# Hybrid layer: windowed attention, depthwise convolution, layer normalisation, routed experts

A Trainium2 kernel in raw Bass, and a series of changes to it. Each change is traced through the code, then its result is given.

The kernel runs one layer over 2048 prompt tokens and 8 sample tokens, with one instruction queue per engine and explicit semaphores for all ordering between them. After a projection phase over 17 tiles, a loop of 19 steps (`STEPS = NT + 3`) projects queries, keys and values and computes attention tile by tile. In that same loop the depthwise convolution runs as 16 chunks: the sync queue loads a chunk of `toe` into one of two halves, the tensor engine multiplies it with the gathered windows in `ug` into the PSUM tensor `M1`, and the scalar engine copies `M1` into `conv_sb`. `toe_in0` and `toe_in1` count loads, `pe_cv` counts multiplied chunks and `cv_ev` counts copied chunks. `conv_sb` is then stored to `conv_dram`, `w_out` is loaded into the columns of `big` that become free, and the output projection, the router and the experts follow.

## The inputs

The reference program's inputs, by name, type and shape:

~~~text
x_prompt: float32 [1, 2048, 1024]
x_sample: float32 [8, 1, 1024]
cache_k: float32 [1, 8, 128, 2, 64]
cache_v: float32 [1, 8, 128, 2, 64]
state_conv: float32 [1, 8, 30, 512]
w_in: float32 [1, 1024, 1792]
b_in: float32 [1, 1792]
sinks: float32 [1, 8]
conv_w: float32 [1, 31, 512]
conv_b: float32 [1, 512]
ln_conv_g: float32 [1, 512]
ln_conv_b: float32 [1, 512]
w_out: float32 [1, 1024, 1024]
b_out: float32 [1, 1024]
ln1_g: float32 [1, 1024]
ln1_b: float32 [1, 1024]
w_router_group: float32 [1, 1024, 4]
w_router_expert: float32 [1, 1024, 4, 8]
w1: float32 [1, 32, 1024, 256]
w3: float32 [1, 32, 1024, 256]
w2: float32 [1, 32, 256, 1024]
ln2_g: float32 [1, 1024]
ln2_b: float32 [1, 1024]
~~~

## The kernel

This version passes the check below. Parts that the changes do not touch are left out, as marked.

~~~python
from contextlib import ExitStack
import numpy as np
import concourse.bass as bass
from concourse import mybir
F32 = mybir.dt.float32
I32 = mybir.dt.int32
U32 = mybir.dt.uint32
ALU = mybir.AluOpType
ACT = mybir.ActivationFunctionType
AX = mybir.AxisListType.X
P = 128
D = 1024
SEQ = 2048
DEC = 8
HEADS, KVH, HD = 8, 2, 64
G = HEADS // KVH
HALF = HD // 2
AD = HEADS * HD
KVD = KVH * HD
WIN = 128
CH = D - AD
TAPS = 31
IN = AD + 2 * KVD + 2 * CH
NG, EPG = 4, 8
NE = NG * EPG
FF = 256
EPS = 1e-5
ALPHA = 2.0 ** 0.25
SCALE = HD ** -0.5
NEG = -1e30
PAST = 16384
QKV = AD + 2 * KVD
KD = D // P
CC = CH // P
NT = SEQ // P
TOK = SEQ + DEC
PAIRS = 2 * TOK
NB = (PAIRS + NE * (P - 1)) // P
RING = 3
WR = 4
WCOLS = 2 * KD * FF + 2 * D
WINS = SEQ // 32
SPAN = 32 + TAPS - 1
CHUNKS = 16
MAXC = -(-TOK // P)
NBT = 64
assert NB <= NBT
UN = 6
CAP = MAXC * P
# ... lines 50 to 55 left out
NCONST = _n
def constants():
    c = np.zeros((P, NCONST), np.float32)
    def put(name, value):
        a, b = _c[name]
        c[:, a:b] = value
# ... lines 62 to 81 left out
def empty_slots():
    return np.stack([TOK + np.arange(NE * CAP) % P, np.zeros(NE * CAP)], 1).astype(np.float32)
def laid_out(inputs):
# ... lines 85 to 102 left out
    got["cw"] = per_channel.reshape(TAPS + 3, CC, P).transpose(2, 1, 0).reshape(P, CC * (TAPS + 3))
    toe = np.zeros((CHUNKS, P, 8, 2, 2, 32), np.float32)
    channel = np.arange(CH).reshape(2, 2, CHUNKS, 8)
    for c in range(2):
        for i in range(32):
            toe[:, c * SPAN + i:c * SPAN + i + TAPS, :, :, c, i] = got["conv_w"][:, channel[c]].transpose(2, 0, 3, 1)
            toe[:, 2 * SPAN + c, :, :, c, i] = got["conv_b"][0][channel[c]].transpose(1, 2, 0)
    got["toe"] = toe.reshape(CHUNKS, P, 1024)
    wr = np.concatenate([got.pop("w_router_group"), got.pop("w_router_expert")], 1)
    got["wr"] = wr.reshape(P, KD * (NG + NE))
# ... lines 113 to 118 left out
def after(eng, sem, tile, per=1):
    if isinstance(tile, int) and tile < 0:
        return
    eng.wait_ge(sem, (tile + 1) * per)
SEMS = """const_in params_in wc_in0 wc_in1 wc_in2 wqkv_in w_out_in xt_in0 xt_in1 g_init ln1_in pad_in
pe_x c_ev sig_ok u_ok u_st ug_in toe_in0 toe_in1
pe_q q_ev kv_ev rope_q rope_k pe_T T_ev pe_scA pe_scB scA_ev scB_ev nmA_ok nmB_ok expA_ok expB_ok pA_ok pB_ok
pe_fA pe_fB ptA_ev ptB_ev pe_vB at_ev at_st pe_cv cv_ev cvd_st0 cvd_st1
cn_in0 cn_in1 am_in0 am_in1 xr_in0 xr_in1 bx_ok xb_ok cstat_ok cnm_ok z_ev pe_z zl_ok zs_ok mix_ok
pe_o0 pe_o1 o0_ev o1_ev lstat_ok lrs_ok dg_ok lz_ok h_ok h_out0 h_out1 pe_hT hT_ev pe_ro ro_ev ro_nm ro_e1 ro_d ro_e2
# ... lines 129 to 134 left out
def layer(nc, a, o, scratch):
    with ExitStack() as ctx:
        s = {n: ctx.enter_context(nc.semaphore(n)) for n in SEMS}
        def sb(name, cols, dt=F32, rows=P):
            return ctx.enter_context(nc.sbuf_tensor(name, [rows, cols], dt))
        def view(buf, **dims):
            names = list(dims)
            return buf.rearrange(f"p ({' '.join(names)}) -> p {' '.join(names)}", **dims)
# ... lines 143 to 147 left out
        w_conv = view(big[:, 24576:32768], k=KD, n=2 * CH)
        conv_sb = view(big[:, 24576:32768], w=WINS, n=P)
        w_out = view(big[:, 0:8192], k=KD, n=D)
        wmem = big[:, 8192:32768]
# ... lines 152 to 154 left out
        C = {n: const[:, x:y] for n, (x, y) in _c.items()}
# ... lines 156 to 171 left out
        def take(cols):
            at = used[0]
            used[0] += cols
            assert used[0] <= work_cols, used[0]
            return work[:, at:at + cols]
# ... lines 177 to 186 left out
        V = [take(KVD) for _ in range(3)]
# ... lines 188 to 215 left out
        NROW = DEC * (TAPS - 1) // 2
# ... lines 217 to 231 left out
        bank_T = ctx.enter_context(nc.psum_tensor("bank_T", [P, 1024], F32))
        bank_S = ctx.enter_context(nc.psum_tensor("bank_S", [P, 1024], F32))
        P0 = ctx.enter_context(nc.psum_tensor("P0", [P, 512], F32))
        P1 = ctx.enter_context(nc.psum_tensor("P1", [P, 512], F32))
        M0 = ctx.enter_context(nc.psum_tensor("M0", [P, 512], F32))
        M1 = ctx.enter_context(nc.psum_tensor("M1", [P, 512], F32))
        T8 = view(bank_T[:, :], k=KD, t=P)
        CA, CG = (P0, M0), (P1, M1)
        OUT = ((P0[:, :], P1[:, :]), (bank_S[:, 0:512], bank_S[:, 512:]))
        UP = [P0, P1, M1]
# ... lines 242 to 265 left out
        RSTD = ((0, 1), (1, 3), (3, 7), (7, 12), (12, NT + 1))
        def group_of(t):
            return [lo <= t < hi for lo, hi in RSTD].index(True)
        block = ctx.enter_context(nc.Block())
        CONV_IN = list(range(NT + 1))
        QKV_IN = [NT] + list(range(NT))
        OUT_IN = [NT] + list(range(NT))
        LOADS = CONV_IN + QKV_IN
        STEPS = NT + 3
        def rows_of(tile):
            return DEC if tile == NT else P
        def set_bank(i):
            at = (i % KVH) * 4 * P + (i // KVH) * 2 * P
            return bank_S[:, at:at + 2 * P]
        def xT_of(load):
            buf = xT[load % 2]
            return view(buf, k=KD, t=P) if LOADS[load] < NT else view(buf[:, 0:KD * DEC], k=KD, t=DEC)
        def mix_of(c):
            return mixT[c % 2] if OUT_IN[c] < NT else mix_sT
        @block.sync
        def _(sp):
            def load_xT(load):
                tile = LOADS[load]
                after(sp, s["pe_x"], load - 2)
                if tile == NT:
                    sp.dma_start(xT[load % 2][:, 0:KD * DEC], a["xt_sample"]).then_inc(s[f"xt_in{load % 2}"], 16)
                else:
                    sp.dma_start(xT[load % 2], a["xt_prompt"][tile]).then_inc(s[f"xt_in{load % 2}"], 16)
            def load_w_conv(piece, k0, k1):
                src = a["w_conv"].rearrange("p (k n) -> p k n", k=KD)[:, k0:k1, :]
                sp.dma_start(w_conv[:, k0:k1, :], src).then_inc(s[f"wc_in{piece}"], 16)
            def gather_windows(t):
                sp.wait_ge(s["u_st"], 16 * (t + 1))
                for c in range(2):
                    cols = slice(c * 256, (c + 1) * 256)
                    near = u_dram[P * t:P * (t + 1), cols].rearrange("(w j) p -> j w p", j=32)
                    far = u_dram[P * t + 32:P * (t + 1) + 32, cols].rearrange("(w j) p -> j w p", j=32)
                    sp.dma_start(ug[c * SPAN:c * SPAN + 32, 4 * t:4 * t + 4, :], near).then_inc(s["ug_in"], 16)
                    sp.dma_start(ug[c * SPAN + 32:(c + 1) * SPAN, 4 * t:4 * t + 4, :],
                                 far[0:SPAN - 32]).then_inc(s["ug_in"], 16)
            def load_toe(chunk):
                after(sp, s["pe_cv"], chunk - 2)
                sp.dma_start(big[:, 22528 + 1024 * (chunk % 2):22528 + 1024 * (chunk % 2 + 1)],
                             a["toe"][chunk]).then_inc(s[f"toe_in{chunk % 2}"], 16)
            load_xT(0)
            load_w_conv(0, 0, 2)
            load_w_conv(1, 2, 5)
            load_xT(1)
            load_w_conv(2, 5, KD)
            sp.dma_start(u_dram[0:TAPS - 1, :], a["zeros"][0:TAPS - 1, 0:CH]).then_inc(s["pad_in"], 16)
            sp.dma_start(w_qkv, a["w_qkv"].rearrange("p (k n) -> p k n", k=KD)).then_inc(s["wqkv_in"], 16)
            sp.dma_start(slots_dram, a["slots"]).then_inc(s["slots_in"], 16)
            for rows in (h_dram, acc_dram):
                sp.dma_start(rows[TOK:TOK + P, :], a["zeros"]).then_inc(s["dummy_out"], 16)
            sp.dma_start(u_dram[TAPS - 1 + SEQ:, :], a["zeros"][0:2, 0:CH]).then_inc(s["dummy_out"], 16)
            for src, dst in (("cache_k", "new_k_sample"), ("cache_v", "new_v_sample")):
                sp.dma_start(o[dst][:, 0:WIN - 1, :], a[src][:, 1:WIN, :]).then_inc(s["s_kc"], 16)
            sp.dma_start(o["new_conv_sample"][:, 0:TAPS - 2, :], a["state_conv"][:, 1:TAPS - 1, :]).then_inc(s["s_kc"], 16)
            for i, tile in enumerate(CONV_IN):
                load_xT(i + 2)
                if i == 1:
                    sp.wait_ge(s["g_init"], 1)
                    sp.wait_ge(s["pad_in"], 16)
                if i >= 1:
                    gather_windows(i - 1)
                after(sp, s["u_ok"], i)
                if tile < NT:
                    sp.dma_start(u_dram[TAPS - 1 + P * tile:TAPS - 1 + P * (tile + 1), :], u[i % 2]).then_inc(s["u_st"], 16)
                else:
                    sp.dma_start(o["new_conv_sample"][:, TAPS - 2, :], u[i % 2][0:DEC, :]).then_inc(s["s_row"], 16)
                if tile == NT - 1:
                    sp.dma_start(o["new_conv_prompt"], u[i % 2][P - TAPS + 1:P, :]).then_inc(s["last_out"], 16)
            sp.dma_start(Ks[0:WIN - 1], a["cache_k"][:, 1:WIN, :].rearrange("b s n -> s b n")).then_inc(s["s_cache"], 16)
            for i in range(2):
                src = a["state_conv"].rearrange("(i b) j n -> i (b j) n", i=2)[i]
                sp.dma_start(state_n[0:NROW, i], src).then_inc(s["s_state"], 16)
            load_toe(0)
            load_toe(1)
            for step in range(STEPS):
                t = step - 2
                if 0 <= t - 1:
                    after(sp, s["at_ev"], t - 1)
                    sp.dma_start(at_dram[t - 1], at_sb).then_inc(s["at_st"], 16)
                if step == 2:
                    sp.wait_ge(s["pe_sA"], 1)
                    sp.dma_start(Vs[0:WIN - 1], a["cache_v"][:, 1:WIN, :].rearrange("b s n -> s b n")).then_inc(s["s_vs"], 16)
                    sp.dma_start(Vs[WIN - 1:WIN], o["new_v_sample"][:, WIN - 1:WIN, :].rearrange("b s n -> s b n")
                                 ).then_inc(s["s_vs"], 16)
                if step == 1:
                    sp.wait_ge(s["kv_ev"], 1)
                    sp.dma_start(o["new_v_sample"][:, WIN - 1, :], v_s[0:DEC, :]).then_inc(s["s_row"], 16)
                    sp.wait_ge(s["rope_k"], 1)
                    sp.dma_start(o["new_k_sample"][:, WIN - 1, :], k_r[0:DEC, :]).then_inc(s["s_row"], 16)
                    sp.wait_ge(s["s_row"], 48)
                if step + 2 < NT + 1:
                    load_xT(NT + 1 + step + 2)
                if step + 2 < CHUNKS:
                    load_toe(step + 2)
                if step == NT + 2:
                    sp.wait_ge(s["pe_sB"], 1)
                    for i, name in enumerate(("ln1_g", "ln1_b", "b_out")):
                        sp.dma_start(lnx[:, D * i:D * (i + 1)], a[name].partition_broadcast(P)).then_inc(s["ln1_in"], 16)
                if step == CHUNKS:
                    sp.wait_ge(s["cv_ev"], CHUNKS)
                    dst = conv_dram.rearrange("(w i) (c h p) -> c h i w p", i=32, c=2, h=2)
                    for part, (lo, hi) in enumerate(((0, 16), (16, WINS))):
                        for h in range(2):
                            for c in range(2):
                                at = h * 64 + c * 32
                                sp.dma_start(dst[c, h][:, lo:hi, :], conv_sb[at:at + 32, lo:hi, :]).then_inc(s[f"cvd_st{part}"], 16)
                        if part == 0:
                            sp.wait_ge(s["pe_cv"], CHUNKS)
                            sp.dma_start(w_out, a["w_out"].rearrange("p (k n) -> p k n", k=KD)).then_inc(s["w_out_in"], 16)
                if step == NT + 1:
                    after(sp, s["rope_k"], NT)
                    sp.dma_start(o["new_k_prompt"], k_r).then_inc(s["last_out"], 16)
                    after(sp, s["kv_ev"], NT)
                    sp.dma_start(o["new_v_prompt"], V[(NT - 1) % 3]).then_inc(s["last_out"], 16)
            def load(e, q):
                at = q * WCOLS
                for m, name in enumerate(("w1", "w3", "w2")):
                    k = 2 if name == "w2" else KD
                    cols = D if name == "w2" else FF
                    if not isinstance(e, int):
                        sp.wait_ge(s["eids_ok"], 1)
                    if not isinstance(e, int) or e:
                        sp.wait_ge(s[f"w{m}_ld"], e * 16)
                    src = a[name][bass.ds(e, 1)].rearrange("e (p k) n -> (e p) (k n)", k=k)
                    sp.dma_start(wmem[:, at:at + k * cols], src).then_inc(s[f"w{m}_ld"], 16)
                    at += k * cols
            def load_conv(c):
                tile = OUT_IN[c]
                if tile == NT:
                    return
                after(sp, s["z_ev"], c - 2)
                sp.wait_ge(s["cvd_st0"], 64)
                if tile >= 4:
                    sp.wait_ge(s["cvd_st1"], 64)
                sp.dma_start(cn[c % 2], conv_dram[P * tile:P * (tile + 1), :]).then_inc(s[f"cn_in{c % 2}"], 16)
            def load_attn(c):
                tile = OUT_IN[c]
                if tile == NT:
                    return
                after(sp, s["pe_o1"], c - 2)
                sp.wait_ge(s["at_st"], 16 * NT)
                sp.dma_start(mixT[c % 2][:, 0:G, :].rearrange("p g t -> p (g t)"), at_dram[tile]).then_inc(s[f"am_in{c % 2}"], 16)
            def load_x(c):
                tile = OUT_IN[c]
                after(sp, s["o1_ev"], c - 2)
                src = a["x_sample"] if tile == NT else a["x_prompt"][P * tile:P * (tile + 1), :]
                sp.dma_start(xb[c % 2][0:rows_of(tile), :], src).then_inc(s[f"xr_in{c % 2}"], 16)
            def store_h(c):
                tile = OUT_IN[c]
                n = rows_of(tile)
                after(sp, s["h_ok"], c)
                sp.dma_start(h_dram[P * tile:P * tile + n, :], r[c % 2][0:n, :]).then_inc(s[f"h_out{c % 2}"], 16)
                sp.dma_start(acc_dram[P * tile:P * tile + n, :], r[c % 2][0:n, :]).then_inc(s[f"h_out{c % 2}"], 16)
# ... lines 423 to 449 left out
            def replace(e, q):
                done = sp.value_load(cum_i[0:1, bass.ds(e - WR, 1)], min_val=1, max_val=NB + 1)
                sp.wait_ge(s["eids_ok"], 1)
                sp.wait_ge(s["pe_dn"], done)
                load(e, q)
# ... lines 455 to 470 left out
        def _(pe):
# ... lines 472 to 484 left out
            def project_in(dst, load, c0, c1, sem):
                lhs, n = xT_of(load), rows_of(LOADS[load])
                for k in range(KD):
                    last = mm(dst[0:n, 0:c1 - c0], lhs[:, k, :], w_qkv[:, k, c0:c1], start=(k == 0), stop=(k == KD - 1))
                last.then_inc(sem, 1)
            def turn_qk(t):
                after(pe, s["rope_q"], t + 1)
                after(pe, s["rope_k"], t + 1)
                after(pe, s["scB_ev"], t - 1)
                for g in range(G):
                    tr(bank_S[:, g * P:(g + 1) * P], q_r[:, g * P:(g + 1) * P], ident)
                tr(bank_S[:, AD:AD + P], k_r, ident).then_inc(s["pe_T"], 1)
            def scores(half, sem):
                for i in range(4):
                    gg, kv = divmod(i, KVH)
                    last = mm(set_bank(i), qT[kv * HD:(kv + 1) * HD, 2 * half + gg, :],
                              kT2[kv * HD:(kv + 1) * HD, :], start=True, stop=True)
                last.then_inc(sem, 1)
            def flip(sm_h, sem):
                for i in range(4):
                    for w in range(2):
                        last = tr(T8[:, 2 * i + w, :], sm_h[:, i, w * P:(w + 1) * P], ident)
                last.then_inc(sem, 1)
            def values(t, half, pt):
                pt4 = pt.rearrange("p (g kv) w t -> p g kv w t", kv=KVH)
                for w in range(2):
                    key_tile = t if w == t % 2 else t - 1
                    for kv in range(KVH):
                        last = mm(M0[kv * HD:(kv + 1) * HD, half * 2 * P:(half + 1) * 2 * P],
                                  V[key_tile % 3][:, kv * HD:(kv + 1) * HD], pt4[:, :, kv, w, :],
                                  start=(w == 0), stop=(w == 1))
                return last
            def conv_part(chunk, part):
                if part == 0:
                    if chunk == 0:
                        pe.wait_ge(s["ug_in"], 16 * 4 * NT)
                        after(pe, s["c_ev"], NT)
                    pe.wait_ge(s[f"toe_in{chunk % 2}"], 16 * (chunk // 2 + 1))
                    after(pe, s["cv_ev"], chunk - 1)
                for slot in range(4 * part, 4 * part + 4):
                    for h in range(2):
                        channel = h * P + chunk * 8 + slot
                        last = mm(M1[h * 64:(h + 1) * 64, slot * 64:(slot + 1) * 64],
                                  toe[chunk % 2][0:2 * SPAN + 2, slot, h, :], ug[0:2 * SPAN + 2, :, channel],
                                  start=True, stop=True)
                if part == 1:
                    last.then_inc(s["pe_cv"], 1)
            def sample_piece(step):
                if step == 1:
# ... lines 534 to 536 left out
                    pe.wait_ge(s["rope_k"], 1)
                    for b in range(DEC):
                        tr(T8[:, b, 0:WIN - 1], Ks[0:WIN - 1, b, :], ident[0:WIN - 1, 0:WIN - 1])
                    for g in range(G):
                        tr(M0[:, g * DEC:(g + 1) * DEC], q_r[0:DEC, g * P:(g + 1) * P], ident[0:DEC, 0:DEC])
                    for c in range(CC):
                        tr(M0[:, 64 + c * DEC:64 + (c + 1) * DEC], u[NT % 2][0:DEC, c * P:(c + 1) * P], ident[0:DEC, 0:DEC])
                    tr(M0[:, 96:96 + DEC], k_r[0:DEC, :], ident[0:DEC, 0:DEC])
                    for c in range(CC):
                        for i in range(2):
                            at = (c // 2) * 512 + (c % 2) * 2 * NROW + i * NROW
                            last = tr(bank_S[:, at:at + NROW], state_n[0:NROW, i, c * P:(c + 1) * P],
                                      ident[0:NROW, 0:NROW])
                    last.then_inc(s["pe_sA"], 1)
                elif step == 2:
                    pe.wait_ge(s["sA_ev"], 1)
                    for b in range(DEC):
                        for kv in range(KVH):
                            half = slice(kv * HD, (kv + 1) * HD)
                            dst = (M0[:, b * G:(b + 1) * G], bank_T[:, b * G:(b + 1) * G])[kv]
                            last = mm(dst, KsT[half, b, :], qTs[half, :, b], start=True, stop=True)
                    last.then_inc(s["pe_sB"], 1)
                elif step == 3:
                    pe.wait_ge(s["sA_ev"], 2)
                    tr(M0[0:64, 128:256], sT, ident).then_inc(s["pe_sC"], 1)
                elif step == 4:
                    pe.wait_ge(s["s_p"], 1)
                    tr(M0[:, 128:192], Ps, ident[0:64, 0:64]).then_inc(s["pe_sD"], 1)
                elif step == 5:
                    pe.wait_ge(s["sD_ev"], 1)
                    pe.wait_ge(s["s_vs"], 32)
                    for b in range(DEC):
                        last = mm(M0[:, 256 + b * HEADS:256 + (b + 1) * HEADS], Vs[:, b, :],
                                  PTs[:, b * HEADS:(b + 1) * HEADS], start=True, stop=True)
                    last.then_inc(s["pe_sF"], 1)
                elif step == 6:
                    pe.wait_ge(s["sconv_ok"], 1)
                    for c in range(CC):
                        last = tr(M0[0:DEC, c * P:(c + 1) * P], conv_s[:, c, :], ident)
                    last.then_inc(s["pe_sN"], 1)
            SAMPLE_DONE = {2: ("sA_ev", 2), 3: ("s_exp", 1), 4: ("sD_ev", 1), 5: ("s_fin", 1), 6: ("sN_ev", 1)}
            pe.wait_ge(s["const_in"], 16)
            pe.wait_ge(s["wqkv_in"], 16)
            after(pe, s["c_ev"], NT)
            for step in range(STEPS):
                t = step - 2
                I, S, VB = step <= NT, 0 <= t < NT, 0 <= t - 1 < NT
                load = NT + 1 + step
                if S:
                    if t == 0:
                        pe.wait_ge(s["sA_ev"], 1)
                    turn_qk(t)
                if step < CHUNKS:
                    conv_part(step, 0)
                if VB:
                    after(pe, s["ptB_ev"], t - 1)
                    values(t - 1, 1, ptB).then_inc(s["pe_vB"], 1)
                if S:
                    after(pe, s["T_ev"], t)
                    scores(0, s["pe_scA"])
                if I:
                    pe.wait_ge(s[f"xt_in{load % 2}"], 16 * (load // 2 + 1))
                    after(pe, s["q_ev"], step - 1)
                    project_in(P0, load, 0, AD, s["pe_q"])
                if 1 <= step <= 6:
                    if VB:
                        after(pe, s["at_ev"], t - 1)
                    sample_piece(step)
                if S:
                    after(pe, s["scA_ev"], t)
                    scores(1, s["pe_scB"])
                if I:
                    after(pe, s["kv_ev"], step - 1)
                    project_in(P1, load, AD, QKV, s["pe_x"])
                if S:
                    if step in SAMPLE_DONE:
                        name, count = SAMPLE_DONE[step]
                        pe.wait_ge(s[name], count)
                    after(pe, s["pA_ok"], t)
                    after(pe, s["ptB_ev"], t - 1)
                    flip(smA, s["pe_fA"])
                if step < CHUNKS:
                    conv_part(step, 1)
                if S:
                    after(pe, s["ptA_ev"], t)
                    after(pe, s["at_ev"], t - 1)
                    after(pe, s["kv_ev"], t + 1)
                    values(t, 0, ptA)
                    after(pe, s["pB_ok"], t)
                    flip(smB, s["pe_fB"])
            def turn_z(c):
                n = rows_of(OUT_IN[c])
                after(pe, s["z_ev"], c)
                after(pe, s["zl_ok"], c - 1)
                for q in range(CC):
                    last = tr(M1[:, q * P:q * P + n], z[c % 2][0:n, q * P:(q + 1) * P], ident[0:n, 0:n])
                last.then_inc(s["pe_z"], 1)
            def project_out(c, half, sem):
                n = rows_of(OUT_IN[c])
                lhs = mix_of(c)
                for k in range(KD):
                    if k == 0 and half == 0 and OUT_IN[c] < NT:
                        pe.wait_ge(s[f"am_in{c % 2}"], 16 * ((c - 1) // 2 + 1))
                    if k == G and half == 0:
                        after(pe, s["mix_ok"], c)
                    last = mm(OUT[c % 2][half][0:n, :], lhs[:, k, :], w_out[:, k, half * 512:(half + 1) * 512],
                              start=(k == 0), stop=(k == KD - 1))
                last.then_inc(s[sem], 1)
            def turn_h(c):
                n = rows_of(OUT_IN[c])
                after(pe, s["h_ok"], c)
                after(pe, s["hT_ev"], c - 1)
                for k in range(KD):
                    last = tr(T8[:, k, 0:n], r[c % 2][0:n, k::KD], ident[0:n, 0:n])
                last.then_inc(s["pe_hT"], 1)
            def router(c):
                n = rows_of(OUT_IN[c])
                after(pe, s["hT_ev"], c)
                after(pe, s["ro_ev"], c - 1)
                after(pe, s["rk_ev"], c - 1)
                for k in range(KD):
                    last = mm(M0[0:n, 0:NG + NE], hT[:, k, 0:n], wr_v[:, k, :], start=(k == 0), stop=(k == KD - 1))
                last.then_inc(s["pe_ro"], 1)
            def rank(c):
                n = rows_of(OUT_IN[c])
                after(pe, s["oh_ok"], c)
                after(pe, s["rk_ev"], c - 1)
                mm(M0[0:n, 64:64 + NE], C["before"][0:n, 0:n], ohs[0:n, :], start=True, stop=True)
                mm(M0[:, 64 + NE:64 + 2 * NE], C["ones"][0:n, :], ohs[0:n, :], start=True, stop=True).then_inc(s["pe_rk"], 1)
            after(pe, s["at_ev"], NT - 1)
            after(pe, s["cv_ev"], CHUNKS - 1)
            after(pe, s["q_ev"], NT)
            after(pe, s["kv_ev"], NT)
            turn_z(0)
            pe.wait_ge(s["w_out_in"], 16)
# ... lines 672 to 695 left out
            def turn(b, j, i):
                pe.wait_ge(s[f"xg_in{j}"], 16 * (i + 1))
                after(pe, s["xgT_ev"], b - 1)
                for k in range(KD):
                    last = tr(T8[:, k, :], xg[j][:, k::KD], ident)
                last.then_inc(s["pe_xg"], 1)
# ... lines 702 to 713 left out
            def turn_g(b):
                after(pe, s["g_ok"], b)
                after(pe, s["gT_ev"], b - 1)
                for k in range(2):
                    last = tr(M0[:, k * P:(k + 1) * P], gu[:, k::2], ident)
                last.then_inc(s["pe_gT"], 1)
# ... lines 720 to 753 left out
        def _(act):
# ... lines 755 to 765 left out
            def exps(smx, c0, sem_in, sem_out, t):
                after(act, sem_in, t)
                for i in range(G):
                    fn(smx[:, i, :], smx[:, i, :], ACT.Exp, bias=nm[:, c0 + i:c0 + i + 1], scale=SCALE,
                       accum_out=rs[:, c0 + i:c0 + i + 1])
                fn(es[:, c0:c0 + G], dd[:, c0:c0 + G], ACT.Exp).then_inc(sem_out, 1)
            def sample_piece(step):
                if step == 1:
                    act.wait_ge(s["pe_sA"], 1)
                    for c in range(CC):
                        at = (c // 2) * 512 + (c % 2) * 2 * NROW
                        fn(ext[:, c, :, 0:TAPS - 1], bank_S[:, at:at + 2 * NROW].rearrange("p (b j) -> p b j", b=DEC), ACT.Copy)
                    fn(ext[:, :, :, TAPS - 1], view(M0[:, 64:96], c=CC, b=DEC), ACT.Copy)
                    fn(KsT[:, :, 0:WIN - 1], T8[:, :, 0:WIN - 1], ACT.Copy)
                    fn(KsT[:, :, WIN - 1], M0[:, 96:96 + DEC], ACT.Copy)
                    fn(qTs.rearrange("p g b -> p (g b)"), M0[:, 0:32], ACT.Copy).then_inc(s["sA_ev"], 1)
                elif step == 2:
                    act.wait_ge(s["pe_sB"], 1)
                    sT4 = view(sT, b=DEC, kv=KVH, g=G)
                    for kv, bank in enumerate((M0[:, 0:DEC * G], bank_T[:, 0:DEC * G])):
                        last = fn(sT4[:, :, kv, :], view(bank, b=DEC, g=G), ACT.Copy)
                    last.then_inc(s["sA_ev"], 1)
                elif step == 3:
                    act.wait_ge(s["sm_ok"], 1)
                    fn(Ps, M0[0:64, 128:256], ACT.Exp, bias=s_nm, scale=SCALE, accum_out=s_rs)
                    fn(s_es, s_dd, ACT.Exp).then_inc(s["s_exp"], 1)
                elif step == 4:
                    act.wait_ge(s["pe_sD"], 1)
                    fn(PTs, M0[:, 128:192], ACT.Copy).then_inc(s["sD_ev"], 1)
                elif step == 5:
                    act.wait_ge(s["pe_sF"], 1)
                    o_v = M0[:, 256:256 + 64].rearrange("p (b kv g) -> p kv g b", b=DEC, kv=KVH)
                    fn(mix_sT[0:HD, 0:G], o_v[0:HD, 0], ACT.Copy)
                    fn(mix_sT[HD:P, 0:G], o_v[HD:P, 1], ACT.Copy).then_inc(s["s_fin"], 1)
                elif step == 6:
                    act.wait_ge(s["pe_sN"], 1)
                    fn(cn[0][0:DEC, :], M0[0:DEC, :], ACT.Copy).then_inc(s["sN_ev"], 1)
            for step in range(STEPS):
                t = step - 2
                S, VB = 0 <= t < NT, 0 <= t - 1 < NT
                if S:
                    after(act, s["pe_T"], t)
                    if t == 0:
                        act.wait_ge(s["g_init"], 1)
                    fn(qT.rearrange("p g t -> p (g t)"), bank_S[:, 0:AD], ACT.Copy)
                    fn(kT2[:, (t % 2) * P:(t % 2 + 1) * P], bank_S[:, AD:AD + P], ACT.Copy).then_inc(s["T_ev"], 1)
                if VB:
                    after(act, s["pe_vB"], t - 1)
                    after(act, s["at_st"], t - 2, per=16)
                    fn(at_sb, M0[:, :], ACT.Copy).then_inc(s["at_ev"], 1)
                if S:
                    exps(smA, 0, s["nmA_ok"], s["expA_ok"], t)
                if 1 <= step <= 6:
                    sample_piece(step)
                if S:
                    exps(smB, G, s["nmB_ok"], s["expB_ok"], t)
                    after(act, s["pe_fA"], t)
                    fn(ptA.rearrange("p i w t -> p (i w t)"), bank_T[:, :], ACT.Copy).then_inc(s["ptA_ev"], 1)
                if step < CHUNKS:
                    after(act, s["pe_cv"], step)
                    fn(conv_sb[:, :, step * 8:step * 8 + 8], M1[:, :].rearrange("p (j w) -> p w j", j=8),
                       ACT.Copy).then_inc(s["cv_ev"], 1)
                if S:
                    after(act, s["pe_fB"], t)
                    fn(ptB.rearrange("p i w t -> p (i w t)"), bank_T[:, :], ACT.Copy).then_inc(s["ptB_ev"], 1)
            def normal_conv(c):
                n = rows_of(OUT_IN[c])
                after(act, s["cnm_ok"], c)
                after(act, s["pe_z"], c - 2)
                fn(z[c % 2][0:n, :], cn[c % 2][0:n, :], ACT.Identity, bias=cnm[c % 2][0:n, :],
                   scale=crs[c % 2][0:n, :]).then_inc(s["z_ev"], 1)
            def swish_conv(c):
                n = rows_of(OUT_IN[c])
                after(act, s["zl_ok"], c)
                fn(zsig[:, :, 0:n], zlin[:, :, 0:n], ACT.Sigmoid).then_inc(s["zs_ok"], 1)
            def scale_h(c):
                n = rows_of(OUT_IN[c])
                after(act, s["dg_ok"], c)
                after(act, s["lrs_ok"], c)
                fn(r[c % 2][0:n, :], r[c % 2][0:n, :], ACT.Copy, scale=lrs[0:n, :]).then_inc(s["lz_ok"], 1)
            def gate_exps(c):
                n = rows_of(OUT_IN[c])
                after(act, s["ro_nm"], c)
                fn(eg4[0:n, :], lg8[0:n, 0:NG], ACT.Exp, bias=ngm[0:n, :], scale=1.0, accum_out=gsum[0:n, :]).then_inc(s["ro_e1"], 1)
                after(act, s["ro_d"], c)
                fn(re2[0:n, :], rd[0:n, :], ACT.Exp).then_inc(s["ro_e2"], 1)
            def turned_h(c):
                n = rows_of(OUT_IN[c])
                after(act, s["pe_hT"], c)
                after(act, s["pe_ro"], c - 1)
                fn(hT[:, :, 0:n], T8[:, :, 0:n], ACT.Copy).then_inc(s["hT_ev"], 1)
            normal_conv(0)
            normal_conv(1)
            swish_conv(0)
            for c in range(NT + 3):
                if 0 <= c - 1 <= NT:
                    scale_h(c - 1)
                if c + 2 <= NT:
                    normal_conv(c + 2)
                if c + 1 <= NT:
                    swish_conv(c + 1)
                if 0 <= c - 2:
                    gate_exps(c - 2)
                if 0 <= c - 1 <= NT:
                    turned_h(c - 1)
            act.wait_ge(s["eids_ok"], 1)
            act.wait_ge(s["sc_out0"], 32 * (NT // 2 + 1))
            act.wait_ge(s["sc_out1"], 32 * (NT // 2))
            n_blocks = act.value_load(nblk_i[0:1, :], min_val=PAIRS // P + 1, max_val=NB)
            def slots(b, j6):
                at = act.value_load(block_i[0:1, bass.ds(b + 2 * NBT, 1)], min_val=0, max_val=NE * CAP - P)
                act.dma_start(tab[:, j6], slots_dram[bass.ds(at, P), :]).then_inc(s[f"tab_in{j6 % RING}"], 16)
            def turned(b):
                after(act, s["pe_xg"], b)
                after(act, s["pe_up"], b - 1)
                fn(xgT.rearrange("p k t -> p (k t)"), bank_T[:, :], ACT.Copy).then_inc(s["xgT_ev"], 1)
            def gated(b, j):
                after(act, s["pe_up"], b)
                after(act, s["g_ok"], b - 1)
                fn(sg, UP[j][:, 0:FF], ACT.Sigmoid).then_inc(s["a_sig"], 1)
            def result(b, j, j6):
                after(act, s["pe_dn"], b + 1)
                after(act, s["y_out"], b - RING, per=16)
                fn(ye[:, j * D:j * D + 512], bank_S[:, 0:512], ACT.Copy, scale=tab[:, j6, 1:2]).then_inc(s["y_ev0"], 1)
            for b in range(RING):
                slots(b, b)
# ... lines 892 to 909 left out
            for t in range(NT + 1):
# ... lines 911 to 913 left out
                zz = out_t[0:n, t]
                fn(zz, zz, ACT.Copy, scale=c_rs[0:n, t:t + 1]).then_inc(s["c_z"], 1)
        @block.vector
        def _(v):
# ... lines 918 to 982 left out
            def sample_max():
                v.wait_ge(s["pe_sC"], 1)
                nc.vector.tensor_reduce(s_mx, M0[0:64, 128:256], AX, ALU.max)
                v.drain()
                stt(s_nm, s_mx, -SCALE, s_ns, ALU.mult, ALU.min)
                v.drain()
                tt(s_dd, s_nm, s_ns, ALU.subtract).then_inc(s["sm_ok"], 1)
            def sample_norm():
                v.wait_ge(s["s_exp"], 1)
                tt(s_li, s_rs, s_es, ALU.add)
                v.drain()
                nc.vector.reciprocal(s_li, s_li)
                v.drain()
                ts(Ps, Ps, s_li, None, ALU.mult).then_inc(s["s_p"], 1)
            for step in range(STEPS):
                t = step - 2
                I, S = step <= NT, 0 <= t < NT
# ... lines 1000 to 1043 left out
            def gain_conv(c):
                n = rows_of(OUT_IN[c])
                after(v, s["pe_z"], c)
                for q in range(CC):
                    last = ts(zlin[:, q, 0:n], M1[:, q * P:q * P + n], cw[:, q, TAPS + 1:TAPS + 2],
                              cw[:, q, TAPS + 2:TAPS + 3], ALU.mult, ALU.add)
                last.then_inc(s["zl_ok"], 1)
            def mix_conv(c):
                n = rows_of(OUT_IN[c])
                after(v, s["zs_ok"], c)
                after(v, s["pe_o1"], c - 2)
                tt(mix_of(c)[:, G:KD, 0:n], zlin[:, :, 0:n], zsig[:, :, 0:n], ALU.mult).then_inc(s["mix_ok"], 1)
# ... lines 1056 to 1186 left out
            def swiglu(b, j):
                after(v, s["a_sig"], b)
                tt(gs, UP[j][:, 0:FF], sg, ALU.mult)
                v.drain()
                after(v, s["pe_gT"], b - 1)
                tt(gu, UP[j][:, FF:2 * FF], gs, ALU.mult).then_inc(s["g_ok"], 1)
            def turned(b):
                after(v, s["pe_gT"], b)
                after(v, s["pe_dn"], b)
                cp(gT.rearrange("p k t -> p (k t)"), M0[:, 0:FF]).then_inc(s["gT_ev"], 1)
            def result(b, j, j6):
                after(v, s["pe_dn"], b + 1)
                after(v, s["y_out"], b - RING, per=16)
                ts(ye[:, j * D + 512:(j + 1) * D], bank_S[:, 512:], tab[:, j6, 1:2], None, ALU.mult).then_inc(s["y_ev1"], 1)
# ... lines 1201 to 1240 left out
            def hold_ge(sem, value):
                g.wait_ge(sem, value)
                if not isinstance(value, int):
                    col[0] += 1
                    gtt(tick[:, col[0]:col[0] + 1], tick[:, 0:1], tick[:, 0:1], ALU.add)
            def hold(sem, tile):
                if isinstance(tile, int):
                    after(g, sem, tile)
                else:
                    hold_ge(sem, tile + 1)
# ... lines 1251 to 1264 left out
            def rstd_h(c):
                n = rows_of(OUT_IN[c])
                after(g, s["lstat_ok"], c)
                gts(lve[0:n, :], lmv[0:n, 1:2], EPS, None, ALU.add)
                g.drain()
                gtt(lrs[0:n, :], lve[0:n, :], C["mhalf"][0:n, :], ALU.pow).then_inc(s["lrs_ok"], 1)
            def bias_x(c):
                n, b = rows_of(OUT_IN[c]), c % 2
                g.wait_ge(s[f"xr_in{b}"], 16 * (c // 2 + 1))
                gtt(xb[b][0:n, :], xb[b][0:n, :], bx[0:n, :], ALU.add).then_inc(s["xb_ok"], 1)
            def scatter(c):
                n, b = rows_of(OUT_IN[c]), c % 2
                if c == 0:
                    g.wait_ge(s["slots_in"], 16)
                after(g, s["slot_ok"], c)
                for k in range(2):
                    g.indirect_dma_start(slots_dram, bass.IndirectOffsetOnAxis(ap=slot_i[b][0:n, k:k + 1], axis=0),
                                         slot_v[b][0:n, 2 * k:2 * k + 2], None).then_inc(s[f"sc_out{b}"], 16)
            def bias_h(c):
                n = rows_of(OUT_IN[c])
                after(g, s["lz_ok"], c)
                gtt(r[c % 2][0:n, :], r[c % 2][0:n, :], ln_b[0:n, :], ALU.add).then_inc(s["h_ok"], 1)
# ... lines 1287 to 1304 left out
            def gather(b, j, j6, i):
                hold_ge(s[f"tab_in{j}"], 16 * (i * (UN // RING) + j6 // RING + 1))
                hold(s["pe_xg"], b - RING)
                gcp(idx[:, j6:j6 + 1], tab[:, j6, 0:1]).then_inc(s["idx_ok"], 1)
                hold_ge(s["idx_ok"], b + 1)
                g.indirect_dma_start(xg[j], None, h_dram,
                                     bass.IndirectOffsetOnAxis(ap=idx[:, j6:j6 + 1], axis=0)).then_inc(s[f"xg_in{j}"], 16)
            def add_rows(b, j, j6):
                hold(s["y_ev0"], b)
                hold(s["y_ev1"], b)
                if not isinstance(b, int) or b:
                    hold_ge(s["y_out"], 16 * b)
                g.indirect_dma_start(acc_dram, bass.IndirectOffsetOnAxis(ap=idx[:, j6:j6 + 1], axis=0),
                                     ye[:, j * D:(j + 1) * D], None, compute_op=ALU.add).then_inc(s["y_out"], 16)
# ... lines 1319 to 1342 left out
INS = {
# ... lines 1344 to 1349 left out
OUTS = {
# ... lines 1351 to 1357 left out
def kernel(**inputs):
# ... lines 1359 to 1362 left out
    for name, value in arrays.items():
        a[name[3:]] = nc.dram_tensor(name, value.shape, F32, kind="ExternalInput").ap()
    o = {name: nc.dram_tensor(f"out_{name}", flat, F32, kind="ExternalOutput").ap()
         for name, (flat, _) in OUTS.items()}
    h_dram = nc.dram_tensor("h_rows", (TOK + P, D), F32, kind="Internal").ap()
    acc_dram = nc.dram_tensor("sum_rows", (TOK + P, D), F32, kind="Internal").ap()
    slots_dram = nc.dram_tensor("slot_rows", (NE * CAP, 2), F32, kind="Internal").ap()
    u_dram = nc.dram_tensor("u_rows", (SEQ + 32, CH), F32, kind="Internal").ap()
    conv_dram = nc.dram_tensor("conv_rows", (SEQ, CH), F32, kind="Internal").ap()
    at_dram = nc.dram_tensor("attn_cols", (NT, P, AD), F32, kind="Internal").ap()
# ... lines 1373 to 1376 left out
~~~

## The check

Each version is built for the chip and then run in the instruction-level simulator with its race detector on. The run must end, and the outputs must be finite and agree with the reference within bounds. A version can fail by a data race (a PSUM bank conflict among them), a semaphore race, a deadlock, NaN or inf, wrong values, a read of memory that it has not written, or a refusal by the build. The simulator fills memory that was never written with NaN and refuses most reads of bytes that still belong to an earlier tile.

## Change 1, to the kernel above

~~~diff
--- before.py
+++ after.py
@@ -339,8 +339,8 @@
             for i in range(2):
                 src = a["state_conv"].rearrange("(i b) j n -> i (b j) n", i=2)[i]
                 sp.dma_start(state_n[0:NROW, i], src).then_inc(s["s_state"], 16)
-            load_toe(0)
-            load_toe(1)
+            for chunk in range(CHUNKS):
+                load_toe(chunk)
             for step in range(STEPS):
                 t = step - 2
                 if 0 <= t - 1:
@@ -359,13 +359,11 @@
                     sp.wait_ge(s["s_row"], 48)
                 if step + 2 < NT + 1:
                     load_xT(NT + 1 + step + 2)
-                if step + 2 < CHUNKS:
-                    load_toe(step + 2)
                 if step == NT + 2:
                     sp.wait_ge(s["pe_sB"], 1)
                     for i, name in enumerate(("ln1_g", "ln1_b", "b_out")):
                         sp.dma_start(lnx[:, D * i:D * (i + 1)], a[name].partition_broadcast(P)).then_inc(s["ln1_in"], 16)
-                if step == CHUNKS:
+                if step == 3:
                     sp.wait_ge(s["cv_ev"], CHUNKS)
                     dst = conv_dram.rearrange("(w i) (c h p) -> c h i w p", i=32, c=2, h=2)
                     for part, (lo, hi) in enumerate(((0, 16), (16, WINS))):
@@ -586,8 +584,10 @@
                     if t == 0:
                         pe.wait_ge(s["sA_ev"], 1)
                     turn_qk(t)
-                if step < CHUNKS:
-                    conv_part(step, 0)
+                if step == 0:
+                    for chunk in range(CHUNKS):
+                        conv_part(chunk, 0)
+                        conv_part(chunk, 1)
                 if VB:
                     after(pe, s["ptB_ev"], t - 1)
                     values(t - 1, 1, ptB).then_inc(s["pe_vB"], 1)
@@ -615,8 +615,6 @@
                     after(pe, s["pA_ok"], t)
                     after(pe, s["ptB_ev"], t - 1)
                     flip(smA, s["pe_fA"])
-                if step < CHUNKS:
-                    conv_part(step, 1)
                 if S:
                     after(pe, s["ptA_ev"], t)
                     after(pe, s["at_ev"], t - 1)
@@ -821,10 +819,11 @@
                     exps(smB, G, s["nmB_ok"], s["expB_ok"], t)
                     after(act, s["pe_fA"], t)
                     fn(ptA.rearrange("p i w t -> p (i w t)"), bank_T[:, :], ACT.Copy).then_inc(s["ptA_ev"], 1)
-                if step < CHUNKS:
-                    after(act, s["pe_cv"], step)
-                    fn(conv_sb[:, :, step * 8:step * 8 + 8], M1[:, :].rearrange("p (j w) -> p w j", j=8),
-                       ACT.Copy).then_inc(s["cv_ev"], 1)
+                if step == 0:
+                    for chunk in range(CHUNKS):
+                        after(act, s["pe_cv"], chunk)
+                        fn(conv_sb[:, :, chunk * 8:chunk * 8 + 8], M1[:, :].rearrange("p (j w) -> p w j", j=8),
+                           ACT.Copy).then_inc(s["cv_ev"], 1)
                 if S:
                     after(act, s["pe_fB"], t)
                     fn(ptB.rearrange("p i w t -> p (i w t)"), bank_T[:, :], ACT.Copy).then_inc(s["ptB_ev"], 1)
~~~

The change runs all CHUNKS convolution chunks in step 0 on the tensor and scalar queues, loads their `toe` chunks ahead of the sync queue's step loop, and moves the `conv_dram` stores and the `w_out` load to step 3. Two things are to be checked: whether the waits on `toe_in0`, `toe_in1`, `pe_cv` and `cv_ev` can all be met in the new queue orders, and whether every read of the columns of `big` under `w_out` precedes its load.

`load_toe` executes `after(sp, s["pe_cv"], chunk - 2)`: chunks 0 and 1 load freely, and chunk k waits for `pe_cv` at k - 1. `conv_part(k, 0)` needs its `toe_in` semaphore at 16·(k // 2 + 1) and `cv_ev` at k. The copy of chunk k needs `pe_cv` at k + 1. At step 0 `S` is false, so no attention wait stands ahead on the tensor or scalar queue, and the 64 gathers behind `ug_in` are issued before the toe loads. Every wait points to a lower chunk or an earlier stage of the same one, so `pe_cv` and `cv_ev` reach 16.

The `w_out` load stands behind `sp.wait_ge(s["pe_cv"], CHUNKS)`. The increment sits on each chunk's last matmul, and the Trainium skill ("TensorE: Matmul & The Clock Gate") states that matmuls end in program order, so 16 covers every read of `ug`. `toe` starts at column 22528 and `conv_sb` at 24576, past `w_out`'s 8192. The kernel above issues this load without waiting for step 16's `project_in`, so `w_qkv` lies elsewhere too.

Verdict: it passes the check.

Result: the version passed the check.

## Change 2, on top of change 1

~~~diff
--- before.py
+++ after.py
@@ -339,8 +339,8 @@
             for i in range(2):
                 src = a["state_conv"].rearrange("(i b) j n -> i (b j) n", i=2)[i]
                 sp.dma_start(state_n[0:NROW, i], src).then_inc(s["s_state"], 16)
-            for chunk in range(CHUNKS):
-                load_toe(chunk)
+            load_toe(0)
+            load_toe(1)
             for step in range(STEPS):
                 t = step - 2
                 if 0 <= t - 1:
@@ -359,6 +359,9 @@
                     sp.wait_ge(s["s_row"], 48)
                 if step + 2 < NT + 1:
                     load_xT(NT + 1 + step + 2)
+                if step == 0:
+                    for chunk in range(2, CHUNKS):
+                        load_toe(chunk)
                 if step == NT + 2:
                     sp.wait_ge(s["pe_sB"], 1)
                     for i, name in enumerate(("ln1_g", "ln1_b", "b_out")):
~~~

The change issues only the first two `load_toe` calls before the step loop and the other fourteen inside step 0, after that step's `load_xT`. Two things are to be checked: whether each half of `toe` is rewritten only after `conv_part` has read it, and whether the `pe_x` count that this `load_xT` waits for is reached without any of the chunks loaded after it.

`load_toe(k)` writes half k % 2 of `toe` and waits for `pe_cv` at k - 1. That increment sits on the last matmul of chunk k - 2, the previous reader of the half, and matmuls end in program order. Each rewrite therefore follows its reads, and this place holds.

In step 0 the sync queue first calls `load_xT(NT + 1 + step + 2)`, which is load 19, and `after(sp, s["pe_x"], load - 2)` asks for `pe_x` at 18. `pe_x` counts one per load: the 17 convolution loads give 17, and the eighteenth comes from `project_in(P1, load, AD, QKV, s["pe_x"])` in the tensor queue's step 0. That queue runs all 16 chunks before either `project_in` of the step.

Chunks 0 and 1 pass. `conv_part(2, 0)` then waits for `toe_in0` at 32, while only `load_toe(0)` has raised it, to 16. `load_toe(2)` stands behind load 19 on the sync queue, load 19 waits for the projection, and the projection stands behind chunk 2. The circle is closed and neither queue moves again.

Verdict: it deadlocks.

Result: the version deadlocked.

~~~text
DeadlockException: Deadlock detected!
simulate(): machine quiescent with 19 timeline(s) still parked — deadlock:
  core 0 I-1118: parked on SemWait { wait: SyncWait { sync_type: semaphore, id: 118, ant_name: Some("toe_in0"), wait_mode: sem_ge_imm, wait_value: Some(32), wait_reg: None }, receive_overhead_ns: 12 }
  core 0 I-223: parked on SemWait { wait: SyncWait { sync_type: semaphore, id: 112, ant_name: Some("pe_x"), wait_mode: sem_ge_imm, wait_value: Some(18), wait_reg: None }, receive_overhead_ns: 0 }
  core 0 I-4413: parked on SemWait { wait: SyncWait { sync_type: semaphore, id: 144, ant_name: Some("pe_cv"), wait_mode: sem_ge_imm, wait_value: Some(3), wait_reg: None }, receive_overhead_ns: 8 }
[cut]
~~~

## Change 3, on top of change 1

~~~diff
--- before.py
+++ after.py
@@ -363,7 +363,7 @@
                     sp.wait_ge(s["pe_sB"], 1)
                     for i, name in enumerate(("ln1_g", "ln1_b", "b_out")):
                         sp.dma_start(lnx[:, D * i:D * (i + 1)], a[name].partition_broadcast(P)).then_inc(s["ln1_in"], 16)
-                if step == 3:
+                if step == CHUNKS:
                     sp.wait_ge(s["cv_ev"], CHUNKS)
                     dst = conv_dram.rearrange("(w i) (c h p) -> c h i w p", i=32, c=2, h=2)
                     for part, (lo, hi) in enumerate(((0, 16), (16, WINS))):
~~~

The change moves the `conv_dram` stores and the `w_out` load on the sync queue from step 3 to step CHUNKS, leaving the convolution itself in step 0. Two things are to be checked: whether `conv_sb` keeps its contents until those later stores have read it, and whether the sync queue reaches step CHUNKS without depending on any wait for `cvd_st0`, `cvd_st1` or `w_out_in`.

`conv_sb` is `big[:, 24576:32768]`. The scalar queue fills it in step 0 with 16 copies of 8 positions, 128 in all, and no later step copies into it. `toe` ends at column 24576 and `w_out` at 8192, so neither load touches it. The expert loads reach these columns through `wmem`, but their function `load` is defined behind the step loop, and against it the stores stand where the kernel above has them. `sp.wait_ge(s["cv_ev"], CHUNKS)` orders the stores behind all 16 copies.

Through step 16 the sync queue waits for `at_ev` up to 14, `pe_x` up to 32, `pe_sA`, `kv_ev`, `rope_k` and `s_row`, then `cv_ev` and `pe_cv` at 16, both complete since step 0. `cvd_st0` and `cvd_st1` are waited for in `load_conv`, behind the loop, and `pe.wait_ge(s["w_out_in"], 16)` follows the tensor queue's 19 steps. In step 16 the store of `at_dram[13]` is issued ahead of the moved block, so the scalar queue's next `at_st` wait, 224, is fed. No step depends on the moved block.

Verdict: it passes the check.

Result: the version passed the check.
